# A change to a kernel

A Trainium2 kernel in raw Bass. Each change is traced through the code before it is run; then its result is given, and at the end why.

## The inputs

From the reference program:

~~~python
D_MODEL = 1024
BATCH = 1
SEQ = 512
DEPTH = 1
DEC_BATCH = 8
DEC_SEQ = 8
PAST_LEN = 4096
PAGE_SIZE = 128
MIX_WIDTH = D_MODEL
SB_HEAD_DIM = 64
SB_WIDTH = MIX_WIDTH // 2
SB_HEADS = SB_WIDTH // SB_HEAD_DIM
SB_SCALE = SB_HEAD_DIM ** -0.5
SB_BIAS_INIT = -7.0
CONV_CH = MIX_WIDTH - SB_WIDTH
CONV_GROUP_DIM = 64
CONV_GROUPS = CONV_CH // CONV_GROUP_DIM
CONV_K = 3
IN_WIDTH = 3 * SB_WIDTH + 3 * CONV_CH
N_MEM = 256
CA_HEADS = 4
CA_HEAD_DIM = 128
CA_WIDTH = CA_HEADS * CA_HEAD_DIM
CA_SCALE = CA_HEAD_DIM ** -0.5
D_FF = ((8 * D_MODEL // 3 + 255) // 256) * 256
BLOCK_Q = 128
EPS = 1e-6
kernel_name = "hymba_stickbreak_shortconv_decode_step"
~~~

The reference program's inputs, by name, type and shape:

~~~text
x_prompt: float32 [1, 512, 1024]
x_sample: float32 [8, 8, 1024]
mem_prompt: float32 [1, 256, 1024]
cache_sb_k: float32 [1, 320, 128, 8, 64]
cache_sb_v: float32 [1, 320, 128, 8, 64]
cache_mem_k: float32 [1, 8, 256, 4, 128]
cache_mem_v: float32 [1, 8, 256, 4, 128]
state_conv: float32 [1, 8, 2, 512]
page_table: int32 [8, 32]
g_mix: float32 [1, 1024]
w_in: float32 [1, 1024, 3072]
sb_bias: float32 [1, 8]
w_conv: float32 [1, 3, 512]
g_attn_out: float32 [1, 512]
g_conv_out: float32 [1, 512]
w_out: float32 [1, 1024, 1024]
g_mem: float32 [1, 1024]
g_ca: float32 [1, 1024]
w_cq: float32 [1, 1024, 512]
w_ck: float32 [1, 1024, 512]
w_cv: float32 [1, 1024, 512]
w_co: float32 [1, 512, 1024]
g_ffn: float32 [1, 1024]
w_gate: float32 [1, 1024, 2816]
w_up: float32 [1, 1024, 2816]
w_down: float32 [1, 2816, 1024]
g_final: float32 [1024]
~~~

## The kernel

This version passes the check below. Parts that the changes do not touch are left out, as marked.

~~~python
from contextlib import ExitStack
import numpy as np
import concourse.bass as bass
from concourse import mybir
F32 = mybir.dt.float32
F32R = mybir.dt.float32r
I32 = mybir.dt.int32
ALU = mybir.AluOpType
ACT = mybir.ActivationFunctionType
AX = mybir.AxisListType
P = 128
D = 1024
KD = D // P
SEQ = 512
NB = SEQ // P
BS, TS = 8, 8
NS = BS * TS
T = SEQ + NS
HALF = T // 2
HEADS, HD = 8, 64
HP = HEADS * HD // P
CH = 512
# ... lines 23 to 37 left out
G_MIX, G_MEM, G_CA, G_FFN, G_FIN, G_ATT, G_CONV, W_CONV, NVEC = 0, 8, 16, 24, 32, 40, 44, 48, 60
C_ID, C_SMASK, C_CMASK, C_SEL, NCONST = 0, 128, 384, 512, 640
def hybrid_layer(nc, x_p, x_s, mem, ck, cv, cmk, cmv, st_conv, ptab, g_mix, w_in, sb_bias, w_conv,
# ... lines 41 to 44 left out
    with ctx:
# ... lines 46 to 56 left out
        def sem(name):
            return ctx.enter_context(nc.semaphore(name))
        R_X, R_H, R_P = region(KD * T * 4), region(2 * KD * T * 4), region(24 * T * 4)
        R_W, R_M, R_K = region(6 * 8192), region(16384), region(8192)
        R_V, R_C, R_R = region(14336), region(4096), region(2304 + 1024 + 1024 + 320)
        xT = at("xT", [KD, T], R_X)
        h_hi = at("h_hi", [KD, T], R_H, F32R)
        h_lo = at("h_lo", [KD, T], R_H + KD * T * 4, F32R)
        pT = at("pT", [24, T], R_P)
# ... lines 66 to 68 left out
        rstd = at("rstd", [T], R_R)
# ... lines 70 to 72 left out
        x_sq = at("x_sq", [D], R_P + 38912)
        x_dg = at("x_dg", [5, P], R_P + 43008)
        x_tok = at("x_tok", [5, D], R_P + 18432)
        WS_PLACE = ((0, 1, R_H + 18432), (1, 3, R_H + 24576), (3, 5, R_W + 16384), (5, 8, R_P))
        w_s = [at(f"w_s{a}", [b - a, 3 * CH], off) for a, b, off in WS_PLACE]
        xg_s = at("xg_s", [KD, NS], R_P + 20 * T * 4)
        q_rows = at("q_rows", [CH], R_P + 21 * T * 4)
        ks_rows = at("ks_rows", [CH], R_P + 22 * T * 4)
# ... lines 81 to 89 left out
        v_tok = at("v_tok", [5, CH], R_V)
        k_rows = at("k_rows", [NB, CH], R_H + 24576)
        T_Q, T_K, T_A, T_B, T_C, T_U = 0, 4, 8, 12, 16, 20
# ... lines 93 to 146 left out
        ident = cc[:, C_ID:C_ID + P]
        cvec = at("cvec", [NVEC], R_C + 2560)
        ones = at("ones", [P], R_C + 2816)
        cst = at("cst", [8], R_C + 3328)
        bias_p = at("bias_p", [2, HEADS], R_C + 3360)
        bias_s = at("bias_s", [2], R_C + 3424)
        bias_col = at("bias_col", [1], R_C + 3456)
        bias_dg = at("bias_dg", [HEADS], R_C + 3488)
# ... lines 155 to 157 left out
        x_ss = at("x_ss", [8], R_C + 4032)
        y_r = at("y_r", [5], R_C + 4064)
        ps = ctx.enter_context(nc.psum_tensor("ps", [P, 8, 512], F32))
        def halves(ap):
            return ap.rearrange("p (a b) -> p a b", a=2)
        def tiled(ap, f=P):
            return ap.rearrange("p (a f) -> p a f", f=f)
        def kview(w):
            return w[0].rearrange("(k p) n -> p k n", p=P)
        views = {"inb": kview(w_in)[:, :, T_B * P:], "in": kview(w_in), "ck": kview(w_ck), "cv": kview(w_cv), "out": kview(w_out),
                 "cq": kview(w_cq), "co": kview(w_co), "gate": kview(w_gate), "up": kview(w_up),
                 "down": kview(w_down)}
        STAGES = [("inb", 8, 3), ("in", 8, 3), ("ck", 8, 1), ("cv", 8, 1), ("out", 8, 2), ("cq", 8, 1), ("co", 4, 2),
                  ("gu0", 8, 6), ("down0", 6, 4), ("gu1", 8, 5), ("down1", 5, 4)]
        FF0 = (0, 12)
        NAMES = [name for name, _, _ in STAGES]
        KN = {name: kn for name, kn, _ in STAGES}
        PAIRS = {name: pairs for name, _, pairs in STAGES}
        SLOT0 = {name: sum(2 * p for _, _, p in STAGES[:i]) for i, name in enumerate(NAMES)}
        WS0 = {name: SLOT0[name] - SLOT0["out"] for name in NAMES}
# ... lines 178 to 185 stand in the diff
        s_whi, s_wlo = sem("weights_hi"), sem("weights_lo")
        s_half_hi, s_half_lo = sem("half_slot_hi"), sem("half_slot_lo")
        s_wsl = [sem(f"sample_weights{i}") for i in range(4)]
        s_qkv, s_rs, s_qrows = sem("sample_qkv"), sem("sample_rstd"), sem("sample_q_k_v")
        s_mrow = sem("memory_rows_loaded")
        s_ghi, s_glo, s_gt, s_gf = sem("tile_hi"), sem("tile_lo"), sem("tile_summed"), sem("tile_evacuated")
        s_it, s_ic = sem("rows_transposed"), sem("rows_copied")
        s_csq = sem("conv_squares")
        GEMMS = [n for n in NAMES if n not in FRONT]
        s_tile = {n: sem(f"tile_{n}") for n in GEMMS}
        s_free = {n: sem(f"banks_{n}") for n in GEMMS}
        s_op = {n: sem(f"operand_{n}") for n in ("inb", "ck", "out", "cq", "co", "gu0")}
        s_hi = {n: sem(f"operand_hi_{n}") for n in ("inb", "ck", "out", "cq", "co", "gu0")}
        NORMS = ["inb", "ck", "att", "conv", "cq", "gu0", "fin"]
        s_acc = {n: sem(f"square_added_{n}") for n in ("out", "co", "down1")}
        s_sq = {n: sem(f"squares_{n}") for n in ("inb", "ck", "conv", "att")}
        s_sum = {n: sem(f"sums_{n}") for n in NORMS}
        s_ms = {n: sem(f"meansq_{n}") for n in NORMS}
        s_rt = {n: sem(f"root_{n}") for n in NORMS}
        s_evac = {n: sem(f"evacuated_{n}") for n in ("cq",)}
        s_dve = sem("vector_step")
        s_out, s_kv_out = sem("outputs_stored"), sem("kv_rows_stored")
        s_sig = sem("sigmoid_done")
        s_h, s_hid = sem("hidden_step"), sem("hidden_ready")
        s_y, s_sq_early, s_mix = sem("y_rstd"), sem("early_squares"), sem("mixer_scaled")
        p_ = {n: sem(f"prompt_{n}") for n in ("score", "om", "scan", "weight", "tr",
                                              "copied_a", "copied_d", "out", "out_copied")}
        m_ = {n: sem(f"sample_{n}") for n in ("queries", "k_copied_a", "k_copied_d", "score",
                                              "om", "run", "weight", "tr", "tr_copied", "pv",
                                              "rows", "rows_tr", "rows_copied")}
        s_kp = [sem(f"k_pages{i}") for i in range(4)]
        s_v1 = [sem(f"v_early_pages{i}") for i in range(V1 // 2)]
        s_v2 = [sem(f"v_late_pages{i}") for i in range(V2 // 2)]
        s_ktr, s_vsum = sem("k_page_transposed"), sem("v_page_summed")
        c_ = {n: sem(f"cross_{n}") for n in ("score", "max", "exp", "prob", "tr", "tr_copied", "out", "out_copied",
                                             "queries", "zeroed", "rows", "rows_tr")}
        s_cmk, s_cmv = sem("mem_k_loaded"), [sem("mem_v_loaded0"), sem("mem_v_loaded1")]
# ... lines 223 to 231 left out
        def batch(pairs_):
            a = len(units)
            units.extend(pairs_)
            return range(a, len(units))
        def rows_of(m):
            return P if m < NB else NS
        def to_tokens(src, k0, m, dst):
            r = rows_of(m)
            return [src[:, k0 + j, m * P:m * P + r] for j in range(4)], tiled(dst[0:r, :])
        U_XS = batch([([x_tok[0:NS, NB, (4 * kh + j) * P:(4 * kh + j + 1) * P] for j in range(4)],
                       xT[:, 4 * kh:4 * kh + 4, SEQ:T]) for kh in range(2)])
        U_VEC = batch([([vec_rows[0:NVEC, :]], cvec[:, :].rearrange("p (a f) -> p a f", a=1)),
# ... lines 244 to 251 stand in the diff
                mT[:, 4 * kh:4 * kh + 4, m * P:(m + 1) * P]) for m in range(MT) for kh in range(2)]
        I_MK = [([mkT[:, j, m * P:(m + 1) * P] for j in range(4)], tiled(mk_rows[:, m, :])) for m in range(MT)]
        I_MV = [([mvT[:, j, m * P:(m + 1) * P] for j in range(4)], tiled(mv_tok[:, m, :])) for m in range(MT)]
        I_CS = [([cs[:, j, :] for j in range(4)], cs_rows)]
        ITEMS = {LAST: I_V, LAST + 1: I_K[0:2], LAST + 2: I_K[2:4], LAST + 3: I_M[0:2], LAST + 4: I_M[2:4],
                 LAST + 11: I_MK, CHUNKS - 1: I_CS + I_MV}
        ITEM_BANK = {LAST: (3, 2, 5, 7)}
        FIRST_ITEM = {C: sum(len(v) for k, v in ITEMS.items() if k < C) for C in range(CHUNKS + 1)}
        SLOTS = [("inb", 4, "C", 0), ("inb", 8, "U", 0), ("in", 0, "Q", 0), ("inb", 0, "B", 0), ("in", 4, "K", 0),
                 ("inb", 4, "C", 2), ("inb", 8, "U", 2), ("in", 8, "V", 0), ("inb", 0, "B", 2), ("in", 0, "Q", 2),
# ... lines 262 to 276 left out
        U_SMK = [batch([([smk_tok[b][:, m, j * P:(j + 1) * P] for j in range(4)], smkT[:, b, :, m * P:(m + 1) * P])
# ... lines 278 to 280 left out
        def copied(eng, u):
            eng.wait_ge(s_ev[0], u // 2 + 1)
            eng.wait_ge(s_ev[1], (u + 1) // 2)
        def tr_pe(pe, us):
            for u in us:
                srcs, _ = units[u]
                if u >= 2:
                    pe.wait_ge(s_ev[u % 2], u // 2)
                for j, src in enumerate(srcs):
                    p_in, f = src.shape[0], src.shape[-1]
                    op = nc.tensor.transpose(ps[0:f, 4 + u % 2, j * P:j * P + p_in], src, ident[0:p_in, 0:p_in])
                op.then_inc(s_tr, 1)
        def tr_copy(eng, us, scale=None):
            for u in us:
                srcs, dst = units[u]
                p_in, f = srcs[0].shape[0], srcs[0].shape[-1]
                eng.wait_ge(s_tr, u + 1)
                bank = tiled(ps[0:f, 4 + u % 2, 0:len(srcs) * P])[:, :, 0:p_in]
                c = scale(u) if scale else None
                if eng is nc.vector:
                    op = nc.vector.tensor_copy(dst, bank) if c is None else \
                        nc.vector.tensor_scalar(dst, bank, c, None, ALU.mult)
                else:
                    op = nc.scalar.activation(dst, bank, ACT.Copy, scale=1.0 if c is None else c)
                op.then_inc(s_ev[u % 2], 1)
        def even(us):
            return [u for u in us if u % 2 == 0]
        def odd(us):
            return [u for u in us if u % 2]
        def rms_pe(pe, name, total, n, after=None, bank=6):
            if after:
                pe.wait_ge(s_rt[after], 1)
# ... lines 313 to 318 left out
        def rms_root(act, name, dst, n, feats, bank=6):
            nc.scalar.preload_act_table(ACT.Sqrt)
            act.wait_ge(s_ms[name], 1)
            nc.scalar.activation(halves(dst), ps[:, bank:bank + 2, 0:n // 2], ACT.Sqrt,
                                 bias=cst[:, 0:1], scale=1.0 / feats).then_inc(s_rt[name], 1)
        def rms_inv(dve, name, buf):
            dve.wait_ge(s_rt[name], 1)
            step(dve, nc.vector.reciprocal(buf, buf))
        def hi_parts(act, name, src, g0, tiles, dst0=0):
            for k in tiles:
                scale = 1.0 if g0 is None else cvec[:, g0 + k:g0 + k + 1]
                hi = m_hi if name == "ck" else c_hi if name == "out" and dst0 == 0 else h_hi
                nc.scalar.activation(hi[:, dst0 + k, :], src[:, k, :], ACT.Copy, scale=scale).then_inc(s_hi[name], 1)
# ... lines 332 to 343 left out
        def load_stage(sp, name, grants=()):
            n0, kn = WS0[name], KN[name]
            def body(i, free=True):
                for s in range(2):
                    if free:
                        sp.wait_ge(s_wlo, i * 2 + (n0 + s - 1))
                    if name[:2] == "gu":
                        src = views["gate" if s == 0 else "up"][:, :, bass.ds(i * SLOTW + FF0[int(name[2])] * P, SLOTW)]
                    elif name[:4] == "down":
                        k0 = FF0[int(name[4])] + s * kn
# ... lines 354 to 356 left out
                    sp.dma_start(w_raw[s][:, 0:kn, :], src).then_inc(s_full[s], 16)
# ... lines 358 to 361 left out
        def split_hi(act, name, i, s):
            act.wait_ge(s_full[s], i * 16 + (SLOT0[name] * 8 + 16))
            nc.scalar.activation(w_hi[s][:, 0:KN[name], :], w_raw[s][:, 0:KN[name], :], ACT.Copy).then_inc(s_whi, 1)
# ... lines 365 to 385 left out
        def split_hi_halves(act, name, first, second):
            act.wait_ge(s_full[0], SLOT0[name] * 8 + 16)
            nc.scalar.activation(w_hi[0][:, first, :], w_raw[0][:, first, :], ACT.Copy).then_inc(s_half_hi, 1)
            nc.scalar.activation(w_hi[0][:, second, :], w_raw[0][:, second, :], ACT.Copy).then_inc(s_whi, 1)
# ... lines 390 to 466 left out
        def gemm_out(pe):
# ... lines 468 to 494 left out
            pe.wait_ge(s_rt["att"], 1)
# ... lines 496 to 504 left out
        def k_pages(sp, C):
            for q in range(8):
                if C:
                    sp.wait_ge(s_ktr, 8 * C + q - 7)
# ... lines 509 to 530 left out
        def evac_residual(dve, name, total=None, square=None, scaled=None, next_lo=None):
# ... lines 532 to 535 left out
            def tile(i, j, last=False):
                dve.wait_ge(s_tile[name], i * 4 + (j + 3 if down else j + 1))
                x = tile_of(xT, i * n + j)
                if last and name == "co":
                    next_lo(range(2))
                if name == "out":
                    nc.vector.tensor_tensor(halves(square), pair(2 + j % 2), halves(rstd[:, :]), ALU.mult)\
                        .then_inc(s_mix, 1)
                    dve.wait_ge(s_mix, i * (2 * n) + (2 * j + 1))
                    nc.vector.tensor_tensor(x, x, halves(square), ALU.add).then_inc(s_mix, 1)
                    dve.wait_ge(s_mix, i * (2 * n) + (2 * j + 2))
                nc.vector.tensor_tensor(x, pair(j % 2), x, ALU.add).then_inc(s_free[name], 1)
                if total is not None:
                    if last:
                        next_lo(range(2 if name == "co" else KC, KD))
                    dve.wait_ge(s_free[name], i * n + (j + 3))
                    nc.vector.tensor_tensor(halves(square), x, x, ALU.mult).then_inc(s_acc[name], 1)
                    if scaled is not None:
                        nc.vector.tensor_scalar(tile_of(scaled, i * n + j), x,
                                                cvec[:, bass.ds(i * n + (G_FIN + j), 1)], None, ALU.mult)
                    dve.wait_ge(s_acc[name], i * (2 * n) + (2 * j + 1))
                    nc.vector.tensor_tensor(total[:, :], total[:, :], square[:, :], ALU.add).then_inc(s_acc[name], 1)
                    dve.wait_ge(s_acc[name], i * (2 * n) + (2 * j + 2))
# ... lines 559 to 571 left out
        def cross_exp(act, u):
            act.wait_ge(c_["max"], u + 1)
            for j in range(n_rows(u)):
                z = ps[:, 2 * (u % 2) + j // 2, (j % 2) * NMEM:(j % 2 + 1) * NMEM]
                op = nc.scalar.activation(prob[:, u % 2, j, :], z, ACT.Exp, scale=CA_SCALE,
                                          bias=sm[:, 4 + j:5 + j], accum_out=sm[:, 8 + j:9 + j])
            op.then_inc(c_["exp"], 1)
        def cross_act(act):
# ... lines 580 to 582 left out
            for u in range(UNITS):
# ... lines 584 to 605 left out
                else:
                    nc.scalar.activation(ca_rows[:, :], ps[:, 6 + u % 2, 0:P], ACT.Copy).then_inc(c_["rows"], 1)
# ... lines 608 to 610 left out
                nc.scalar.activation(dst, src, ACT.Copy).then_inc(c_["out_copied"], 1)
        def hidden_dve(dve, half):
# ... lines 613 to 615 left out
            with dve.Fori(0, PAIRS[name]) as i:
# ... lines 617 to 620 left out
                for t in range(2):
# ... lines 622 to 625 left out
                    nc.vector.tensor_tensor(gbuf[:, t, :], gbuf[:, t, :], sbuf_[:, t, :], ALU.mult).then_inc(s_h, 1)
                    dve.wait_ge(s_h, i * 8 + (h0 + 4 * t + 1))
                    nc.vector.tensor_tensor(ubuf[:, t, :], ubuf[:, t, :], gbuf[:, t, :], ALU.mult).then_inc(s_h, 1)
# ... lines 629 to 635 left out
        def cross_queries(dve, gg):
            for b in range(4):
                c0 = SEQ + 32 * gg + 8 * b
                op = nc.vector.tensor_copy(qc[:, b, :, 8 * b:8 * b + 8], caq[:, :, c0:c0 + 8])
            op.then_inc(c_["queries"], 1)
        def cross_max(dve, u):
# ... lines 642 to 648 left out
            nc.vector.tensor_scalar(sm[:, 4:4 + n], sm[:, 0:n], -CA_SCALE, None, ALU.mult).then_inc(c_["max"], 1)
# ... lines 650 to 688 left out
        def cross_pe(pe):
# ... lines 690 to 694 left out
            for u in range(UNITS):
                pe.wait_ge(c_["prob"], u + 1)
                for m in range(MT):
                    for j in range(n_rows(u)):
                        op = nc.tensor.transpose(ps[:, 2 * (u % 2) + m, j * P:(j + 1) * P],
                                                 prob[:, u % 2, j, m * P:(m + 1) * P], ident)
                op.then_inc(c_["tr"], 1)
                if u + 1 < 4:
                    tr_pe(pe, U_SMK[u + 1])
# ... lines 704 to 720 left out
                if u >= CAH:
                    pe.wait_ge(c_["rows"], u - CAH + 1)
                    nc.tensor.transpose(ps[:, 6 + u % 2, P:2 * P], ca_rows[:, :], ident).then_inc(c_["rows_tr"], 1)
                if u + 2 < UNITS:
                    cross_scores(pe, u + 2)
        block = ctx.enter_context(nc.Block())
# ... lines 727 to 733 stand in the diff
            sample_weights(0)
            sample_weights(1)
            sp.dma_start(ptb[0:1, :], ptab.rearrange("(o b) n -> o (b n)", o=1)).then_inc(s_pt, 16)
            sample_weights(2)
            sp.dma_start(cc[:, P:NCONST], shape_consts[:, P:NCONST]).then_inc(s_masks, 16)
            for i in range(2):
                sp.dma_start(x_tok[:, 2 * i:2 * i + 2, :],
                             x_p[0, 2 * i * P:(2 * i + 2) * P].rearrange("(m p) n -> p m n", p=P)).then_inc(s_x[i], 16)
            sample_weights(3)
            sp.wait_ge(s_pt, 16)
            def load_tiles(s):
                if s >= 2:
                    sp.wait_ge(s_gt, 2 * s - 2)
                sp.dma_start(mw_raw[s % 2][:, :, :], slot_source(s)).then_inc(s_full[s % 2], 16)
            load_tiles(0)
            sp.dma_start(m_tok[:, :, :], mem[0].rearrange("(m p) n -> p m n", p=P)).then_inc(s_m, 16)
            load_tiles(1)
            sp.wait_ge(s_pt, 16)
            k_pages(sp, 0)
            for C in range(1, CHUNKS):
                k_pages(sp, C)
# ... lines 755 to 758 left out
                if C == LAST + 2:
                    sp.wait_ge(s_vsum, 8 * LAST)
                    sp.dma_start(m_row[:, :, :], mem[0].rearrange("(m p) n -> p m n", p=P)).then_inc(s_mrow, 16)
                if C in (21, 23):
                    load_tiles(14 + (C - 21) // 2)
            sp.wait_ge(s_gt, TILES + 8)
# ... lines 765 to 767 left out
            sp.wait_ge(s_op["out"], KD)
# ... lines 769 to 771 left out
            sp.wait_ge(s_tile["out"], 4 * PAIRS["out"])
            for b in range(2):
                load_mem(cmv, b, smv_tok[b]).then_inc(s_cmv[0], 16)
            for b in range(2, BS):
                sp.wait_ge(s_tr, U_SMK[(b - 2) // 2][-1] + 1)
# ... lines 777 to 779 left out
            sp.wait_ge(s_kv_out, 16 * 4)
            sp.wait_ge(s_out, 16 * 9)
        @block.gpsimd
        def _(pool):
# ... lines 784 to 792 left out
            pool.wait_ge(s_ev[0], U_X[-1] // 2 + 1)
            pool.wait_ge(s_ev[1], (U_X[-1] + 1) // 2)
            pool.wait_ge(s_sq["inb"], 5)
# ... lines 796 to 812 left out
        @block.scalar
        def _(act):
            for k0, v, n in ((G_MIX, g_mix, 8), (G_MEM, g_mem, 8), (G_CA, g_ca, 8), (G_FFN, g_ffn, 8),
                             (G_ATT, g_att, 4), (G_CONV, g_conv, 4)):
                act.dma_start(vec_rows[k0:k0 + n, :], v[0].rearrange("(k p) -> k p", p=P)).then_inc(s_const, 16)
# ... lines 818 to 840 stand in the diff
                tr_copy(act, even(U_X[2 * m:2 * m + 2]))
            act.wait_ge(s_bmm, 1)
            nc.scalar.activation(bias_p[:, 0, :], ps[:, 6, 0:HEADS], ACT.Copy).then_inc(s_bc, 1)
            nc.scalar.activation(bias_p[:, 1, :], ps[:, 6, 0:HEADS], ACT.Copy, scale=-1.0).then_inc(s_bc, 1)
            nc.scalar.activation(bias_s[:, 0:1], ps[:, 7, 0:1], ACT.Copy).then_inc(s_bc, 1)
            nc.scalar.activation(bias_s[:, 1:2], ps[:, 7, 0:1], ACT.Copy, scale=-1.0).then_inc(s_bc, 1)
            def tile_hi(j):
                if j >= 2:
                    act.wait_ge(s_gt, j - 1)
                s, t = divmod(j, 2)
                act.wait_ge(s_full[s % 2], 16 * (s // 2 + 1))
                nc.scalar.activation(mw_hi[j % 2][:, :, :], mw_raw[s % 2][:, :, t * P:(t + 1) * P], ACT.Copy)\
                    .then_inc(s_ghi, 1)
            def copy_items(C):
                for i, (srcs, dst) in enumerate(ITEMS.get(C, [])):
# ... lines 856 to 860 left out
                    bank = ITEM_BANK.get(C, (3, 2, 1))[i]
                    nc.scalar.activation(dst, tiled(ps[0:f, bank, :]), ACT.Copy).then_inc(s_ic, 1)
            def copy_k(C):
                for q in range(0, 8, 2):
# ... lines 865 to 867 left out
                    nc.scalar.activation(kT[:, q // 4, :, (q % 4) * P:(q % 4 + 1) * P], tiled(ps[:, q % 3, :]),
                                         ACT.Copy).then_inc(m_["k_copied_a"], 1)
            def sample_sigmoids(S, w):
                act.wait_ge(m_["score"], S + 1)
                act.wait_ge(m_["weight"], S)
                nc.scalar.activation(beta_s[:, 0:w], ps[:, 3, 0:w], ACT.Sigmoid, scale=SB_SCALE,
                                     bias=bias_s[:, 0:1])
                nc.scalar.activation(om_s[:, 0:w], ps[:, 3, 0:w], ACT.Sigmoid, scale=-SB_SCALE,
                                     bias=bias_s[:, 1:2]).then_inc(m_["om"], 1)
            def copy_weights(S, new):
                act.wait_ge(m_["tr"], S + 1)
                if new:
                    nc.scalar.activation(awT_s[S > LAST + 1][:, 0, :], ps[:, 4, 0:P], ACT.Copy).then_inc(m_["tr_copied"], 1)
                else:
                    if S == LAST + 2:
                        act.wait_ge(s_gf, TILES)
                    nc.scalar.activation(awT_s[S > LAST + 1][:, :, :], tiled(ps[:, 4, :]), ACT.Copy).then_inc(m_["tr_copied"], 1)
            def prompt_sigmoids(u):
# ... lines 886 to 888 left out
                for h2 in range(2):
# ... lines 890 to 892 left out
                    nc.scalar.activation(beta[:, h2, 0:nk], z, ACT.Sigmoid, scale=SB_SCALE,
                                         bias=bias_p[:, 0, 2 * g + h2:2 * g + h2 + 1])
                    nc.scalar.activation(om[:, h2, 0:nk], z, ACT.Sigmoid, scale=-SB_SCALE,
                                         bias=bias_p[:, 1, 2 * g + h2:2 * g + h2 + 1]).then_inc(p_["om"], 1)
            def copy_prompt_weights(u):
# ... lines 898 to 901 left out
                nc.scalar.activation(awT[:, 0, 0:nk, :], tiled(ps[:, 5, 0:nk * P]), ACT.Copy).then_inc(p_["copied_a"], 1)
# ... lines 903 to 907 left out
            def conv_squares():
                act.wait_ge(s_csq, 1)
                nc.scalar.activation(c_sq[:, :, :], pT[:, T_C:T_C + KC, :], ACT.Square).then_inc(s_sq["conv"], 1)
# ... lines 911 to 913 left out
            def store_k_v():
                act.wait_ge(s_ic, FIRST_ITEM[LAST + 3])
                act.dma_start(out_v_p[0, 0].rearrange("(m p) h d -> p m (h d)", p=P), v_tok[:, 0:NB, :]).then_inc(s_kv_out, 16)
# ... lines 917 to 925 left out
            def group(g, last):
                for c in range(8):
# ... lines 928 to 942 left out
                    if 2 * C + 4 < TILES:
                        tile_hi(2 * C + 4)
                    if C + 1 < CHUNKS and mem_tile_chunk(C + 1):
                        tile_hi(mem_tile_chunk(C + 1))
                    if c < 7:
                        sample_sigmoids(9 * g + c + 2, SEQ)
                    elif not last:
                        sample_sigmoids(9 * g + 9, NS)
# ... lines 951 to 956 left out
                    if C == LAST + 5:
                        act.wait_ge(s_kv_out, 16 * 4)
                        hi_parts(act, "ck", mT, G_MEM, range(KD))
# ... lines 960 to 965 left out
                else:
                    store_memory_v()
                    hi_parts(act, "out", pT[:, T_C:T_C + KC, :], None, range(KC))
                    split_hi_halves(act, "out", HIGH, LOW)
# ... lines 970 to 988 stand in the diff
                act.dma_start(dst[0].rearrange("b t h d -> (b t) (h d)"), src).then_inc(s_kv_out, 16)
            act.wait_ge(s_m, 16)
            for m in range(MT):
                act.wait_ge(s_sq["ck"] if m else s_sq["inb"], m or 5)
# ... lines 993 to 998 stand in the diff
            nc.scalar.preload_act_table(ACT.Sigmoid)
            act.wait_ge(s_bc, 4)
# ... lines 1001 to 1007 stand in the diff
            hi_parts(act, "out", pT[:, T_A:T_A + KC, :], G_ATT, range(KC), KC)
            nc.scalar.activation(sq_a[:, 3, 0:SEQ], pT[:, T_A + 3, 0:SEQ], ACT.Square)
            nc.scalar.activation(sq_a[:, :, SEQ:T], pT[:, T_A:T_A + KC, SEQ:T], ACT.Square).then_inc(s_sq["att"], 1)
            split_hi(act, "out", 0, 1)
            rms_root(act, "att", rstd[:, :], T, CH)
            split_stage(act, "out", first=False)
            def operand(name, g0, prev, first=0):
                def run_():
                    act.wait_ge(s_tile[prev], 4 * PAIRS[prev])
                    for k in range(first, KD):
                        act.wait_ge(s_free[prev], k + 3)
                        hi_parts(act, name, xT, g0, [k])
                return run_
            for k in range(KC):
                act.wait_ge(s_free["out"], k + 3)
                hi_parts(act, "cq", xT, G_CA, [k])
            split_stage(act, "cq", between=operand("cq", G_CA, "out", KC),
                        after=lambda: rms_root(act, "cq", rstd[:, :], T, D))
            cross_act(act)
            def operand_co():
                hi_parts(act, "co", caoT, None, range(CAH))
# ... lines 1029 to 1037 left out
            def after_gu0():
                rms_root(act, "gu0", rstd[:, :], T, D)
# ... lines 1040 to 1044 left out
            nc.scalar.preload_act_table(ACT.Sqrt)
            act.wait_ge(s_ms["fin"], 1)
            nc.scalar.activation(y_r[:, :], ps[:, 6, 0:5], ACT.Sqrt, bias=cst[:, 0:1], scale=1.0 / D)\
                .then_inc(s_rt["fin"], 1)
            act.wait_ge(s_y, 1)
            for m in range(5):
                tr_copy(act, even(U_Y[2 * m:2 * m + 2]), lambda u: y_r[0:rows_of((u - U_Y[0]) // 2), (u - U_Y[0]) // 2:(u - U_Y[0]) // 2 + 1])
                copied(act, U_Y[2 * m + 1])
                if m < NB:
                    act.dma_start(y_p[0, m * P:(m + 1) * P, :], y_rows[:, m, :]).then_inc(s_out, 16)
            act.dma_start(y_s.rearrange("b t n -> (b t) n"), y_rows[0:NS, NB, :]).then_inc(s_out, 16)
        @block.vector
        def _(dve):
            nc.vector.memset(ones[:, :], 1.0).then_inc(s_set, 1)
            nc.vector.memset(cst[:, :], EPS).then_inc(s_set, 1)
            dve.wait_ge(s_id, 16)
            tr_copy(dve, odd(U_XS))
            nc.vector.memset(zeros[:, :], 0.0)
            nc.vector.memset(v_tok[NS:P, NB, :], 0.0)
# ... lines 1064 to 1073 stand in the diff
                u, y = pT[:, T_U + k % 2, :], pT[:, T_C + k, :]
                us, ys = (a[:, SEQ:T].rearrange("p (b t) -> p b t", t=TS) for a in (u, y))
                st = stT[:, k, :].rearrange("p (b j) -> p b j", j=2)
                def add(dst, src, wj):
                    step(dve, nc.vector.scalar_tensor_tensor(out=dst, in0=src, scalar=wj, in1=dst,
                                                             op0=ALU.mult, op1=ALU.add))
                step(dve, nc.vector.tensor_tensor(u, y, u, ALU.mult))
                step(dve, nc.vector.tensor_scalar(y, u, w[2], None, ALU.mult))
# ... lines 1082 to 1089 left out
            def gate(k):
                y = pT[:, T_C + k, :]
                op = nc.vector.tensor_tensor(y, y, pT[:, T_U + 2 + k % 2, :], ALU.mult)
# ... lines 1093 to 1121 left out
            def weights(S, R, w):
                dve.wait_ge(m_["om"], S + 1)
                if w == NS:
                    nc.vector.memset(run_s[:, w:w + 1], 1.0).then_inc(m_["run"], 1)
                    dve.wait_ge(m_["run"], R + 1)
                    R = R + 1
                nc.vector.tensor_tensor_scan(run_s[:, 0:w][:, ::-1], om_s[:, 0:w][:, ::-1], om_s[:, 0:w][:, ::-1],
                                             run_s[:, w:w + 1], ALU.mult, ALU.bypass).then_inc(m_["run"], 1)
                dve.wait_ge(m_["run"], R + 1)
                if w == NS:
                    if S:
                        dve.wait_ge(m_["tr"], S)
                    step(dve, nc.vector.memset(beta_s[:, NS:P], 0.0))
                nc.vector.tensor_tensor(beta_s[:, 0:w], beta_s[:, 0:w], run_s[:, 1:w + 1], ALU.mult)\
                    .then_inc(m_["weight"], 1)
                dve.wait_ge(m_["weight"], S + 1)
                nc.vector.tensor_copy(run_s[:, SEQ:SEQ + 1], run_s[:, 0:1]).then_inc(m_["run"], 1)
                dve.wait_ge(m_["run"], R + 2)
# ... lines 1140 to 1151 left out
            def copy_prompt_weights(u):
# ... lines 1153 to 1155 left out
                nk = u % NB + 1
                nc.vector.tensor_copy(awT[:, 1, 0:nk, :], tiled(ps[:, 7, 0:nk * P])).then_inc(p_["copied_d"], 1)
            def queries(G):
                for s in range(2):
                    for h2 in range(2):
                        op = nc.vector.tensor_copy(
                            q_bd[64 * h2:64 * h2 + 64, s, :, 16 * s + 8 * h2:16 * s + 8 * h2 + 8],
                            pT[64 * h2:64 * h2 + 64, T_Q:T_Q + HP, SEQ + 16 * G + 8 * s:SEQ + 16 * G + 8 * s + 8])
# ... lines 1164 to 1169 left out
            def conv_norm():
                rms_inv(dve, "conv", rstd_c[:, :])
                for k in range(KC):
                    y = pT[:, T_C + k, :]
                    step(dve, nc.vector.scalar_tensor_tensor(out=y, in0=y, scalar=cvec[:, G_CONV + k:G_CONV + k + 1],
                                                             in1=rstd_c[:, :], op0=ALU.mult, op1=ALU.mult))
                step(dve, nc.vector.memset(run[:, :, P:SEQ + 1:P], 1.0))
            def group(g, last):
                for c in range(8):
                    C, u = 8 * g + c, 8 * g + c - LAST
                    if 2 * C + 1 < TILES:
# ... lines 1181 to 1186 stand in the diff
                        evac(2 * C + 2)
                    if mem_tile_chunk(C):
                        evac(mem_tile_chunk(C))
                    if C in (1, 2):
                        convolve(C - 1)
# ... lines 1192 to 1206 left out
                    if c < 7:
                        weights(9 * g + c + 2, 19 * g + 5 + 2 * c, SEQ)
                    if C == LAST + 5:
                        lo_parts(dve, "ck", mT, G_MEM, range(KD))
                if not last:
                    weights(9 * g + 9, 19 * g + 19, NS)
                else:
                    lo_parts(dve, "out", pT[:, T_C:T_C + KC, :], None, range(KC))
                dve.wait_ge(m_["pv"], g + 1)
                nc.vector.tensor_copy(o_pair[:, :, :], tiled(ps[:, 6, 0:2 * P])).then_inc(m_["rows"], 1)
                dve.wait_ge(m_["rows_tr"], g + 1)
                for s in range(2):
                    for h2 in range(2):
                        rows = tiled(ps[64 * h2:64 * h2 + 64, 6, s * P:(s + 1) * P], 32)
                        op = nc.vector.tensor_copy(
                            pT[64 * h2:64 * h2 + 64, T_A:T_A + HP, SEQ + 16 * g + 8 * s:SEQ + 16 * g + 8 * s + 8],
                            rows[:, :, 16 * s + 8 * h2:16 * s + 8 * h2 + 8])
                op.then_inc(m_["rows_copied"], 1)
                if not last:
                    weights(9 * g + 10, 19 * g + 22, SEQ)
            tr_copy(dve, odd(U_X))
            for m in range(5):
                dve.wait_ge(s_sq["inb"], 5)
                op = nc.vector.tensor_scalar(x_dg[0:rows_of(m), m, :], ident[0:rows_of(m), :],
                                             x_ss[0:rows_of(m), m:m + 1], None, ALU.mult)
            op.then_inc(s_sum["inb"], 1)
            dve.wait_ge(s_qkv_a, 1)
# ... lines 1234 to 1244 stand in the diff
                dve.wait_ge(s_sq["ck"], m + 1)
                op = nc.vector.tensor_scalar(m_dg[:, m, :], ident, x_ss[:, 5 + m:6 + m], None, ALU.mult)
            op.then_inc(s_sum["ck"], 1)
            evac(0)
# ... lines 1249 to 1255 stand in the diff
            dve.wait_ge(s_sq_early, 1)
            for k in (1, 2):
                step(dve, nc.vector.tensor_tensor(sq_a[:, 0, 0:SEQ], sq_a[:, 0, 0:SEQ], sq_a[:, k, 0:SEQ], ALU.add))
            dve.wait_ge(p_["out_copied"], 4 * GROUPS)
            lo_parts(dve, "out", pT[:, T_A:T_A + KC, :], G_ATT, range(KC), KC, KC)
# ... lines 1261 to 1265 left out
            rms_inv(dve, "att", rstd[:, :])
            def operand_lo(name, g0):
                return lambda tiles: lo_parts(dve, name, xT, g0, tiles, 0, tiles[0])
# ... lines 1269 to 1271 left out
            rms_inv(dve, "cq", rstd[:, :])
            dve.wait_ge(s_out, 16 * 4)
            evac_scaled(dve, "cq", caq, rstd[:, :])
# ... lines 1275 to 1283 left out
            rms_inv(dve, "gu0", rstd[:, :])
            for half in range(2):
                hidden_dve(dve, half)
                name = f"down{half}"
                grant(s_free[name], 2)
                if half == 0:
# ... lines 1290 to 1294 left out
            dve.wait_ge(s_rt["fin"], 1)
            step(dve, nc.vector.reciprocal(y_r[:, :], y_r[:, :]))
            grant(s_y, 1)
            for m in range(5):
                tr_copy(dve, odd(U_Y[2 * m:2 * m + 2]), lambda u: y_r[0:rows_of((u - U_Y[0]) // 2), (u - U_Y[0]) // 2:(u - U_Y[0]) // 2 + 1])
        @block.tensor
        def _(pe):
# ... lines 1302 to 1320 stand in the diff
                                     start=True, stop=True).then_inc(s_bmm, 1)
                    for m in range(NB):
                        pe.wait_ge(s_x[m // 2], 16)
                        tr_pe(pe, U_X[2 * m:2 * m + 2])
            op.then_inc(s_qkv, 1)
            def x_rms():
                pe.wait_ge(s_sum["inb"], 1)
                pe.wait_ge(s_bc, 4)
# ... lines 1329 to 1335 stand in the diff
                pe.wait_ge(s_rt["inb"], 1)
                for m in range(MT):
                    op = nc.tensor.matmul(ps[:, 6, m * P:(m + 1) * P], ones[:, :], m_dg[:, m, :], start=True, stop=True)
                op.then_inc(s_ms["ck"], 1)
            def tile(j):
# ... lines 1341 to 1348 stand in the diff
                    pe.wait_ge(s_gf, j)
                if kind in "CUB":
                    hi, lo, parts = h_hi, h_lo, [(5, 0, HALF), (7, HALF, T)]
                elif kind in "QKV":
                    hi, lo, parts = h_hi, h_lo, [(5 + 2 * (j % 2), 0, SEQ)]
                else:
                    hi, lo, parts = m_hi, m_lo, [(3, 0, NMEM)]
                t = slice(j % 2 * P, j % 2 * P + P)
                for k in range(KD):
                    if j == 0:
                        pe.wait_ge(s_op["inb"], k + 1)
                    for w, (weights, x) in enumerate(((mw_hi[j % 2][:, k, :], hi), (mw_hi[j % 2][:, k, :], lo),
                                                      (mw_lo[j // 2 % 2][:, k, t], hi))):
                        for bank, a, b in parts:
                            op = nc.tensor.matmul(ps[:, bank, 0:b - a], weights, x[:, k, a:b],
                                                  start=k == 0 and w == 0, stop=k == KD - 1 and w == 2)
                op.then_inc(s_gt, 1)
            def items(C):
                for i, (srcs, _) in enumerate(ITEMS.get(C, [])):
                    bank = ITEM_BANK.get(C, (3, 2, 1))[i]
# ... lines 1369 to 1492 left out
            def group(g, last):
                for c in range(8):
# ... lines 1495 to 1513 left out
                    if C == LAST - 1:
                        pe.wait_ge(s_rt["conv"], 1)
# ... lines 1516 to 1527 left out
                for s in range(2):
                    op = nc.tensor.transpose(ps[:, 6, s * P:(s + 1) * P], o_pair[:, s, :], ident)
                op.then_inc(m_["rows_tr"], 1)
                if not last:
                    weight_transposes(9 * g + 9, 1, u - 1)
# ... lines 1533 to 1543 stand in the diff
            weight_transposes(0, 1, 0)
            scores(0)
            pe.wait_ge(s_rt["ck"], 1)
            new_sums(0)
            for g in range(GROUPS):
# ... lines 1549 to 1559 left out
            for m in range(5):
                op = nc.tensor.matmul(ps[0:rows_of(m), 6, m:m + 1], gbuf[:, 0, m * P:m * P + rows_of(m)],
                                      ones[:, 0:1], start=True, stop=True)
            op.then_inc(s_ms["fin"], 1)
            tr_pe(pe, U_Y)
# ... lines 1565 to 1599 left out
~~~

## The check

Each version is built for the chip and then run in the instruction-level simulator with its race detector on. The run must end, and the outputs must be finite and agree with the reference within bounds. A version can fail by a data race, a semaphore race, a deadlock, NaN or inf, wrong values, a read of memory that it has not written, or a refusal by the build. The simulator fills memory that was never written with NaN and refuses most reads of bytes that still belong to an earlier tile.

## Change 1, to the kernel above

~~~diff
--- before.py
+++ after.py
@@ -178,8 +178,9 @@
         FRONT = ("inb", "in", "ck", "cv")
         s_id, s_x = sem("identity_loaded"), [sem(f"x_loaded{i}") for i in range(3)]
         s_const, s_m, s_pt = sem("consts_loaded"), sem("mem_loaded"), sem("ptab_loaded")
-        s_set, s_masks = sem("ones_and_token_set"), sem("masks_loaded")
+        s_set, s_masks = sem("ones_and_token_set"), sem("masks_and_bias_loaded")
         s_qkv_a, s_vrow = sem("sample_qkv_first_rows"), sem("sample_v_row")
+        s_qk = sem("sample_q_k_transposed_then_copied")
         s_tr, s_ev = sem("unit_transposed"), [sem("bank4_copied"), sem("bank5_copied")]
         s_bmm, s_bc = sem("bias_product"), sem("bias_copied")
         s_full = [sem("weights_loaded0"), sem("weights_loaded1")]
@@ -244,8 +245,6 @@
                        ([st_rows[0:2 * BS, j * P:(j + 1) * P] for j in range(4)], stT[:, :, :])])
         U_X = batch([([x_tok[:, m, (4 * kh + j) * P:(4 * kh + j + 1) * P] for j in range(4)],
                       xT[:, 4 * kh:4 * kh + 4, m * P:(m + 1) * P]) for m in range(NB) for kh in range(2)])
-        U_QK = batch([([r[0:NS, j * P:(j + 1) * P] for j in range(4)], pT[:, t:t + 4, SEQ:T])
-                      for r, t in ((q_rows, T_Q), (ks_rows, T_K))])
         I_V = [([vT[:, j, m * P:(m + 1) * P] for m in range(NB)], v_tok[:, 0:NB, j * P:(j + 1) * P]) for j in range(HP)]
         I_K = [([pT[:, T_K + j, m * P:(m + 1) * P] for m in range(NB)], k_rows[:, :, j * P:(j + 1) * P]) for j in range(HP)]
         I_M = [([m_row[:, m, (4 * kh + j) * P:(4 * kh + j + 1) * P] for j in range(4)],
@@ -727,7 +726,8 @@
         @block.sync
         def _(sp):
             sp.dma_start(cc[:, 0:P], shape_consts[:, 0:P]).then_inc(s_id, 16)
-            sp.dma_start(x_tok[0:NS, NB, :], x_s.rearrange("b t n -> (b t) n")).then_inc(s_x[2], 16)
+            for half in range(2):
+                sp.dma_start(x_tok[half * NS:(half + 1) * NS, NB, :], x_s.rearrange("b t n -> (b t) n")).then_inc(s_x[2], 16)
             def sample_weights(i):
                 k0, k1, _ = WS_PLACE[i]
                 sp.dma_start(w_s[i][:, :, :], views["in"][:, k0:k1, 0:3 * CH]).then_inc(s_wsl[i], 16)
@@ -818,23 +818,22 @@
             act.dma_start(vec_rows[G_FIN:G_FIN + 8, :], g_fin.rearrange("(k p) -> k p", p=P)).then_inc(s_const, 16)
             act.dma_start(vec_rows[W_CONV:NVEC, :], w_conv[0].rearrange("j (k p) -> (j k) p", p=P)).then_inc(s_const, 16)
             act.dma_start(st_rows[0:2 * BS, :], st_conv[0].rearrange("b k n -> (b k) n")).then_inc(s_const, 16)
-            act.dma_start(bias_col[0:HEADS, :], sb_bias[0].rearrange("(h o) -> h o", o=1)).then_inc(s_const, 16)
+            act.dma_start(bias_col[0:HEADS, :], sb_bias[0].rearrange("(h o) -> h o", o=1)).then_inc(s_masks, 16)
             act.wait_ge(s_set, 2)
             def square(m):
-                r = rows_of(m)
                 if m < NB:
                     act.wait_ge(s_x[m // 2], 16)
                     act.wait_ge(s_sq["inb"], m + 1)
                 else:
-                    act.wait_ge(s_x[2], 16)
-                nc.scalar.activation(x_sq[0:r, :], x_tok[0:r, m, :], ACT.Square, accum_out=x_ss[0:r, m:m + 1])\
+                    act.wait_ge(s_x[2], 32)
+                nc.scalar.activation(x_sq[:, :], x_tok[:, m, :], ACT.Square, accum_out=x_ss[:, m:m + 1])\
                     .then_inc(s_sq["inb"], 1)
             tr_copy(act, even(U_XS))
             tr_copy(act, U_VEC)
             square(NB)
             nc.scalar.preload_act_table(ACT.Sqrt)
             act.wait_ge(s_sq["inb"], 1)
-            nc.scalar.activation(x_ss[0:NS, 7:8], x_ss[0:NS, NB:NB + 1], ACT.Sqrt, bias=cst[0:NS, 0:1], scale=1.0 / D)\
+            nc.scalar.activation(x_ss[:, 7:8], x_ss[:, NB:NB + 1], ACT.Sqrt, bias=cst[:, 0:1], scale=1.0 / D)\
                 .then_inc(s_rs, 1)
             for m in range(NB):
                 square(m)
@@ -970,19 +969,20 @@
                     nc.scalar.activation(sq_a[:, 0:3, 0:SEQ], pT[:, T_A:T_A + 3, 0:SEQ], ACT.Square)\
                         .then_inc(s_sq_early, 1)
             copied(act, U_X[-1])
-            hi_parts(act, "inb", xT, G_MIX, range(4))
             tile_hi(0)
-            hi_parts(act, "inb", xT, G_MIX, range(4, KD))
+            hi_parts(act, "inb", xT, G_MIX, range(KD))
             act.wait_ge(s_ms["inb"], 1)
             nc.scalar.activation(rstd[:, 0:SEQ], ps[:, 6, 0:SEQ], ACT.Sqrt, bias=cst[:, 0:1], scale=1.0 / D)
-            nc.scalar.activation(rstd[:, SEQ:T], ps[:, 7, 0:NS], ACT.Sqrt, bias=cst[:, 0:1], scale=1.0 / D)\
+            nc.scalar.activation(rstd[:, SEQ:T], ps[:, 3, 0:NS], ACT.Sqrt, bias=cst[:, 0:1], scale=1.0 / D)\
                 .then_inc(s_rt["inb"], 1)
             act.wait_ge(s_rs, 2)
             act.wait_ge(s_qkv, 1)
             copied(act, U_VEC[-1])
-            nc.scalar.activation(v_tok[0:NS, NB, :], ps[0:NS, 2, :], ACT.Copy, scale=x_ss[0:NS, 7:8]).then_inc(s_vrow, 1)
-            tr_copy(act, even(U_QK))
+            two = ps[:, 0:2, :].rearrange("p b n -> p (b n)")
+            nc.scalar.activation(v_tok[0:NS, NB, :], two[NS:P, 256:768], ACT.Copy, scale=x_ss[NS:P, 7:8]).then_inc(s_vrow, 1)
             tile_hi(1)
+            act.wait_ge(s_qk, 2)
+            nc.scalar.activation(pT[:, T_K:T_K + 4, SEQ:T], tiled(ps[:, 4, 256:512], NS), ACT.Copy).then_inc(s_qk, 1)
             act.wait_ge(s_vrow, 1)
             act.wait_ge(s_qrows, 1)
             for src, dst in ((v_tok[0:NS, NB, :], out_v_s), (ks_rows[0:NS, :], out_k_s)):
@@ -993,6 +993,7 @@
                 nc.scalar.activation(x_sq[:, :], m_tok[:, m, :], ACT.Square,
                                      accum_out=x_ss[:, 5 + m:6 + m]).then_inc(s_sq["ck"], 1)
             copy_k(0)
+            tile_hi(2)
             act.wait_ge(s_ms["ck"], 1)
             nc.scalar.activation(rstd_m[:, :], ps[:, 6, 0:NMEM], ACT.Sqrt, bias=cst[:, 0:1], scale=1.0 / D)\
                 .then_inc(s_rt["ck"], 1)
@@ -1001,7 +1002,6 @@
             sample_sigmoids(0, NS)
             copy_weights(0, True)
             sample_sigmoids(1, SEQ)
-            tile_hi(2)
             for g in range(GROUPS):
                 group(g, g == GROUPS - 1)
             act.wait_ge(m_["rows_copied"], GROUPS)
@@ -1064,10 +1064,11 @@
             copied(dve, U_VEC[-1])
             gain = cvec[:, G_MIX:G_MIX + KD].rearrange("p (k o) -> p k o", o=1).to_broadcast([P, KD, NS])
             nc.vector.tensor_tensor(xg_s[:, :, :], xT[:, :, SEQ:T], gain, ALU.mult).then_inc(s_set, 1)
+            dve.wait_ge(s_masks, 32)
             nc.vector.tensor_scalar(bias_dg[0:HEADS, :], ident[0:HEADS, 0:HEADS], bias_col[0:HEADS, 0:1], None,
                                     ALU.mult).then_inc(s_set, 1)
             dve.wait_ge(s_rs, 1)
-            nc.vector.reciprocal(x_ss[0:NS, 7:8], x_ss[0:NS, 7:8]).then_inc(s_rs, 1)
+            nc.vector.reciprocal(x_ss[:, 7:8], x_ss[:, 7:8]).then_inc(s_rs, 1)
             step(dve, nc.vector.memset(q_bd[:, :, :, :], 0.0))
             def convolve(k):
                 w = [cvec[:, W_CONV + 4 * j + k:W_CONV + 4 * j + k + 1] for j in range(3)]
@@ -1181,6 +1182,8 @@
                         evac(2 * C + 1)
                     if C + 1 < CHUNKS:
                         copy_k(C + 1)
+                    if C == 0:
+                        weights(1, 3, SEQ)
                     if c == 7 and not last:
                         queries(g + 1)
                     if 2 * C + 2 < TILES:
@@ -1234,11 +1237,13 @@
             lo_parts(dve, "inb", xT, G_MIX, range(4))
             dve.wait_ge(s_rs, 2)
             dve.wait_ge(s_qkv, 1)
-            nc.vector.tensor_scalar(ks_rows[0:NS, :], ps[0:NS, 1, :], x_ss[0:NS, 7:8], None, ALU.mult)
+            nc.vector.tensor_scalar(ks_rows[0:NS, 0:256], ps[0:NS, 1, 0:256], x_ss[0:NS, 7:8], None, ALU.mult)
+            nc.vector.tensor_scalar(ks_rows[0:NS, 256:512], ps[NS:P, 0, 0:256], x_ss[NS:P, 7:8], None, ALU.mult)
             nc.vector.tensor_scalar(q_rows[0:NS, :], ps[0:NS, 0, :], x_ss[0:NS, 7:8], None, ALU.mult).then_inc(s_qrows, 1)
             lo_parts(dve, "inb", xT, G_MIX, range(4, KD), 0, 4)
-            tr_copy(dve, odd(U_QK))
-            copied(dve, U_QK[-1])
+            dve.wait_ge(s_qk, 1)
+            nc.vector.tensor_copy(pT[:, T_Q:T_Q + 4, SEQ:T], tiled(ps[:, 4, 0:256], NS)).then_inc(s_qk, 1)
+            dve.wait_ge(s_qk, 2)
             queries(0)
             rms_inv(dve, "inb", rstd[:, :])
             for m in range(MT):
@@ -1249,7 +1254,6 @@
             copy_k(0)
             weights(0, 0, NS)
             rms_inv(dve, "ck", rstd_m[:, :])
-            weights(1, 3, SEQ)
             for g in range(GROUPS):
                 group(g, g == GROUPS - 1)
             grant(s_free["out"], 2)
@@ -1302,19 +1306,21 @@
             pe.wait_ge(s_id, 16)
             pe.wait_ge(s_x[2], 16)
             tr_pe(pe, U_XS)
-            pe.wait_ge(s_const, 16 * 10)
+            pe.wait_ge(s_const, 16 * 9)
             tr_pe(pe, U_VEC)
             pe.wait_ge(s_set, 3)
             for i, (k0, k1, _) in enumerate(WS_PLACE):
                 pe.wait_ge(s_wsl[i], 16)
                 for k in range(k0, k1):
-                    for n in range(3):
-                        op = nc.tensor.matmul(ps[0:NS, n, :], xg_s[:, k, :], w_s[i][:, k - k0, n * CH:(n + 1) * CH],
-                                              start=k == 0, stop=k == KD - 1)
+                    for bank, a, b in ((0, 0, 512), (1, 512, 768)):
+                        for half in range(2):
+                            c0 = 768 * half
+                            op = nc.tensor.matmul(ps[NS * half:NS * (half + 1), bank, 0:b - a], xg_s[:, k, :],
+                                                  w_s[i][:, k - k0, c0 + a:c0 + b], start=k == 0, stop=k == KD - 1)
                 if i == 1:
                     op.then_inc(s_qkv_a, 1)
                 if i == 2:
-                    pe.wait_ge(s_masks, 16)
+                    pe.wait_ge(s_masks, 32)
                     pe.wait_ge(s_set, 4)
                     nc.tensor.matmul(ps[:, 6, 0:HEADS], ones[0:HEADS, :], bias_dg[0:HEADS, :], start=True, stop=True)
                     nc.tensor.matmul(ps[:, 7, 0:1], cc[0:HEADS, C_SEL:C_SEL + P], bias_col[0:HEADS, :],
@@ -1329,7 +1335,7 @@
                 for m in range(5):
                     r = rows_of(m)
                     c = (m % 4) * P
-                    op = nc.tensor.matmul(ps[:, 6 + m // 4, c:c + r], ones[0:r, :], x_dg[0:r, m, 0:r], start=True, stop=True)
+                    op = nc.tensor.matmul(ps[:, 3 if m == NB else 6, c:c + r], ones[0:r, :], x_dg[0:r, m, 0:r], start=True, stop=True)
                 op.then_inc(s_ms["inb"], 1)
             def memory_rms():
                 pe.wait_ge(s_sum["ck"], 1)
@@ -1341,8 +1347,7 @@
                 kind, _ = tile_out(j)
                 pe.wait_ge(s_glo, j + 1)
                 if j == 0:
-                    pe.wait_ge(s_rt["inb"], 1)
-                    copied(pe, U_QK[-1])
+                    copied(pe, U_X[-1])
                 if j == TILES:
                     pe.wait_ge(s_op["ck"], KD)
                 if j and j != TILES:
@@ -1533,11 +1538,17 @@
                     scores(8 * g + 8)
                     new_sums(g + 1)
             x_rms()
+            tile(0)
             pe.wait_ge(s_qrows, 1)
-            tr_pe(pe, U_QK)
-            tile(0)
+            for r, c in ((q_rows, 0), (ks_rows, 256)):
+                for j in range(4):
+                    op = nc.tensor.transpose(ps[:, 4, c + j * NS:c + (j + 1) * NS], r[0:NS, j * P:(j + 1) * P],
+                                             ident[0:NS, 0:NS])
+            op.then_inc(s_qk, 1)
             pe.wait_ge(s_vrow, 1)
             k_transposes(0)
+            pe.wait_ge(s_rt["inb"], 1)
+            pe.wait_ge(s_qk, 3)
             new_scores(0)
             memory_rms()
             tile(1)
~~~

### Trace

1. The hunks in order.
 - Semaphores: `s_masks` renamed, now also counting the bias load; `s_qk` is new.
 - Units: `U_QK` removed, so later unit numbers shift by two.
 - sync: `x_s` is loaded twice, into `x_tok[0:64, NB]` and `x_tok[64:128, NB]`, both on `s_x[2]`.
 - scalar head: `bias_col` counts on `s_masks`; `square` covers 128 partitions and waits for 32; the root is on 128 rows.
 - scalar middle: `hi_parts` merged, `rstd[:, SEQ:T]` from bank 3, v row from banks 0 and 1, K copy from bank 4, `tile_hi(2)` earlier.
 - vector: `s_masks` wait, 128-row reciprocal, `weights(1, 3, SEQ)` moved into C = 0, ks in two pieces, Q copy from bank 4.
 - tensor: `s_const` 144, QKV product in two column halves of banks 0 and 1, `x_rms` in banks 6 and 3, `tile(0)` ahead of the eight transposes, new waits.

2. QKV layout. Half 0 covers columns 0..767: bank 0 holds q, bank 1 columns 0..255 hold k 0..255. Half 1 covers 768..1535 on partitions 64..127: bank 0 columns 0..255 are k 256..511, columns 256..511 are v 0..255, and bank 1 columns 0..255 are v 256..511. `two[NS:P, 256:768]` is thus v in order, 512 wide. The two ks pieces are right too. Outputs start at partitions 0 and 64, which are legal column tiles. Both halves use `start=k == 0` in one bank, but on separate quadrants, and the Trainium skill's PSUM page makes the zero region bank × written quadrants. Values and accumulation hold.

3. Scale for the upper half: `x_ss[NS:P, 7:8]` must exist. The second DMA writes `x_tok[64:128, NB]`; `square(NB)` waits `s_x[2]` for 32, squares all 128 rows and accumulates `x_ss[:, NB]`; the root and reciprocal run over all rows. Written before read; `x_dg` still uses only `rows_of(m)` rows.

4. Does every reader of `s_x[2]` follow the new count? Increments: `for half in range(2): sp.dma_start(x_tok[half * NS:...]).then_inc(s_x[2], 16)`, two DMAs issued back to back with no wait between. Waits: the scalar one is 32, the total, and is sound. The tensor block still reads `pe.wait_ge(s_x[2], 16)` and then `tr_pe(pe, U_XS)`, whose sources are `x_tok[0:NS, NB, ...]`, bytes of half 0 only.
 Can 16 be reached without half 0? Each DMA posts its count in per-engine pieces. Say 10 pieces of half 0 and 6 of half 1 have arrived: the count is 16 while six engines of half 0 have not landed. The skill's DMA page states this for two in-flight DMAs on one semaphore, and says completion is not FIFO for an issuing engine. Being on one sync queue does not order these two loads' increments for the wait.
 Does something else hold the PE back? Before the line stands `pe.wait_ge(s_id, 16)`, which concerns the identity load, a different DMA. Nothing printed closes it. In the version before, one DMA fed this semaphore, so 16 was its total; the second increment has made 16 an intermediate value. This is a wait that different increments can meet, and behind it an unordered read of `x_tok[0:64, NB]`.

5. `s_masks`: two DMAs, from sync and scalar queues, total 32. Printed waits are 32 on vector and on tensor, so both loads are complete. Waits in left-out lines cannot be judged. `s_const` falls from ten DMAs to nine, and the tensor wait is 16 * 9, the total.

6. PSUM reads after `s_qkv`. Vector, after `s_rs` 2 and `s_qkv` 1, reads `ps[NS:P, 0, 0:256]` for ks. Scalar, after the same two counts and `copied(act, U_VEC[-1])`, reads `two[NS:P, 256:768]`, which includes bank 0, partitions 64..127, columns 256..511. That is one bank × quadrant read by two engines. Is there an order? Vector increments `s_qrows`, which scalar waits on only after the v row; scalar increments `s_vrow`, which vector does not wait on in the printed lines. None. The PSUM page counts ScalarE-read with VectorE-read as a collision, disjoint columns included. Before, v was alone in bank 2. This is a second suspicion that stays open, and it comes later than step 4.

7. `s_qk`. PE gives 1 after the eight transposes; vector waits 1, copies Q, gives 2; scalar waits 2, copies K, gives 3; PE waits 3 before `new_scores(0)`. One order only, and bank 4 is read by one engine at a time. Bank 4 was freed by `copied(pe, U_X[-1])` inside `tile(0)`. Vector's own wait for 2 precedes `queries(0)`, which reads the Q columns it wrote. Closed.

8. Bank 3 for the sample rstd: `x_rms` writes bank 3, scalar reads it before `s_rt["inb"]`, and PE waits on that root before `new_scores(0)`. `tile(0)` writes banks 5 and 7: bank 7's bias readers are covered by `pe.wait_ge(s_bc, 4)` in `x_rms`, bank 5 by the copy of the units. `k_transposes(0)` overwrites banks 0..2 after `s_qrows` and `s_vrow`, past both readers.

9. Cycles. `tile(0)` needs `s_op`/`s_glo`; vector's low parts need `s_qkv` and hi parts, neither of which needs the transposes. Scalar's `tile_hi(1)` has no `s_gt` wait (j = 1), so it reaches the `s_qk` wait. `tile_hi(2)` waits `s_gt` 1, given by tile 0. The moved `weights(1, 3, SEQ)` comes after `copy_k(1)`; the PE lines between are left out, so a cycle there cannot be settled, though none shows.

10. Weighing. Layout, scale, `s_qk` and bank 3 hold. The earliest fault is step 4: the tensor wait for 16 on a semaphore that now takes 32 from two in-flight DMAs, present on every schedule as a structure and met almost at the start. Behind it stands the bank 0 collision between vector and scalar reads, which would be B. The forecast is a semaphore race at `pe.wait_ge(s_x[2], 16)`.

Verdict before the run: it fails with a semaphore race (chance of passing: 12 in 100).

### Result

The version failed with a semaphore race.

~~~text
SemaphoreRace: PE (I-11232) waits for semaphore $103 x_loaded2 >= 16, which can be met by SP (I-167) (incremented it to 16) and also by SP (I-168) (incremented it to 32): on hardware the wait may pass after either.
~~~

## Trying a fix

Step 4 found this: semaphore $103 `x_loaded2` is `s_x[2]`, I-11232 is the tensor wait for 16, and I-167 and I-168 are likely the two half loads. The repair needs the full count, 32, so that half 0 has certainly landed.

~~~diff
--- before.py
+++ after.py
@@ -1305,5 +1305,5 @@
         def _(pe):
             pe.wait_ge(s_id, 16)
-            pe.wait_ge(s_x[2], 16)
+            pe.wait_ge(s_x[2], 32)
             tr_pe(pe, U_XS)
             pe.wait_ge(s_const, 16 * 9)
~~~

Two loads of 16 make 32, so both must be complete before `tr_pe(pe, U_XS)` reads `x_tok`. Neither load waits for the tensor engine, so no cycle arises, and the scalar wait is already 32. What may still show is step 6's pair of reads of bank 0, partitions 64 to 127, by vector and scalar, which this patch leaves unordered, or a fault in left-out lines around the moved `weights(1, 3, SEQ)`. Passing is likelier than not. Chance of passing: 77 in 100.

The patched version failed with a data race.

~~~text
PsumBankConflict: PSUM bank conflict (core 0): Activation READ(ps) and the earlier DVE READ(ps) both use PSUM bank 0, partitions 64-95, and nothing orders them: the earlier instruction is DVE instruction #24 and engine Activation is only synchronized with DVE instructions through #18. Two engines may not access one 2048-byte PSUM bank within the same 32-partition quadrant at the same time, reads included and whether or not their bytes overlap (here partitions 64-127 on DVE and 64-127 on Activation): the bank is one single-ported RAM per partition and the hardware does not arbitrate. On trn2 the NEFF runs to completion and NRT reports TRAINIUM_NC_ERROR_TYPE_PSUM_COLLISION (NRT_EXEC_COMPLETED_WITH_ERR, code 1004), a colliding read can return corrupted data and a colliding Activation or DVE write is mostly dropped; measured for every pairing of a PE write, an Activation read or write and a DVE read or write in one block, clean across quadrants and across banks. Order the two with a semaphore wait, or put them on different banks. (neuron-cc's scheduler fences such pairs, in a pass concou
~~~

### A second try, on top of the first

The first fault is gone; another that it hid now shows, the one step 6 left open. Activation and DVE both read bank 0 from partition 64. The quoted text, cut at its end, gives DVE as instruction #24 and Activation's last known DVE step as #18. DVE's read is likely `ps[NS:P, 0, 0:256]` for `ks_rows`; Activation's is `two[NS:P, 256:768]`, whose first 256 columns lie in bank 0. Both wait only for `s_rs` 2 and `s_qkv` 1. The change brought this about by moving v out of bank 2. A repair can order the reads. DVE raises `s_qrows` on the `q_rows` product, after both `ks_rows` products, so Activation's existing wait for it need only move ahead of the v copy.

~~~diff
--- before.py
+++ after.py
@@ -979,4 +979,5 @@
             act.wait_ge(s_qkv, 1)
             copied(act, U_VEC[-1])
+            act.wait_ge(s_qrows, 1)
             two = ps[:, 0:2, :].rearrange("p b n -> p (b n)")
             nc.scalar.activation(v_tok[0:NS, NB, :], two[NS:P, 256:768], ACT.Copy, scale=x_ss[NS:P, 7:8]).then_inc(s_vrow, 1)
@@ -985,5 +986,4 @@
             nc.scalar.activation(pT[:, T_K:T_K + 4, SEQ:T], tiled(ps[:, 4, 256:512], NS), ACT.Copy).then_inc(s_qk, 1)
             act.wait_ge(s_vrow, 1)
-            act.wait_ge(s_qrows, 1)
             for src, dst in ((v_tok[0:NS, NB, :], out_v_s), (ks_rows[0:NS, :], out_k_s)):
                 act.dma_start(dst[0].rearrange("b t h d -> (b t) (h d)"), src).then_inc(s_kv_out, 16)
~~~

After the move, scalar reads banks 0 and 1 only when all three vector products are complete. Vector reaches `s_qrows` without needing `s_vrow` or `tile_hi(1)`, and the scalar root and high parts it depends on stand earlier, so no cycle shows. The `ks_rows` store still follows the wait. No count changes. The remaining risk is a later hidden fault, chiefly around `weights(1, 3, SEQ)` beside left-out lines. Chance of passing: 83 in 100.

The patched version passed the check.

The pass confirms both patches together: 32 covers both loads, and the moved wait orders the bank 0 reads. The two patches cure the two faults, though the version was not run on a chip. The order is a little wider than the fault: the v copy now also waits for the first `ks_rows` product and the q product, which read other quadrants. The try's argument against a cycle passes over the body of `lo_parts`, which is left out; the pass shows no deadlock in the simulator. "Both wait only for `s_rs` 2 and `s_qkv` 1" is false: the v copy also follows `copied(act, U_VEC[-1])`.

## Why change 1 failed

Two in-flight DMAs on one semaphore finish engine by engine, so a count short of their full sum does not by itself prove that a given one has landed: the DMA page warns of this. Before, one DMA of 16 fed `s_x[2]`.

The PSUM page bars two engines from one bank × quadrant at once, reads included. Before, v had bank 2 and k bank 1.

On trn2 the DMA page reports stale partitions from such a shared count; this kernel was not run on a chip.

The trace in hindsight. Step 4 decided the first run. Step 6 foresaw the second fault and was right that no printed wait orders the two reads; the first try left it open, and its run then showed it.

Steps 5 and 9 left waits and a possible cycle open on left-out lines. The patched version's pass shows no deadlock in the simulator for the moved `weights(1, 3, SEQ)`, which the patches left in place.

To carry over. When a change adds an increment to a semaphore, recheck every wait on that semaphore on every engine, including waits whose reader needs only the first DMA's bytes. A wait for less than the new total is safe where each increment that it does not count is ordered after the wait, or after the increments that it counted. When a change moves a result to another PSUM bank, recheck which engines read or write that bank and quadrant, and what orders them.
